# A change to a kernel

A Trainium2 kernel in Tile. Each change is traced through the code before it is run; then its result is given, and at the end why.

## The inputs

From the reference program:

~~~python
D_MODEL = 1024
BATCH = 1
SEQ = 2048
DEPTH = 1
DEC_BATCH = 1
DEC_SEQ = 32
PAST_LEN = 2048
CHUNK = 64
D_MIX = D_MODEL
N_HEADS_ATTN = 8
HEAD_DIM = 64
D_ATTN = N_HEADS_ATTN * HEAD_DIM
D_CONV = D_MIX - D_ATTN
CONV_WIDTH = 3
D_FF = 2816
FFN_CONV_WIDTH = 3
Q_BLOCK = 128
ALPHA = (2 * DEPTH) ** 0.25
BETA = (8 * DEPTH) ** -0.25
LN_EPS = 1e-5
D_IN = 3 * D_ATTN + N_HEADS_ATTN + 3 * D_CONV
SPLITS = [D_ATTN, 2 * D_ATTN, 3 * D_ATTN, 3 * D_ATTN + N_HEADS_ATTN,
          3 * D_ATTN + N_HEADS_ATTN + D_CONV, 3 * D_ATTN + N_HEADS_ATTN + 2 * D_CONV]
kernel_name = "fox_shortconv_convffn_deepnorm_stream_step"
_first_inputs = setup_inputs
_narrow_inputs = setup_inputs
~~~

The reference program's inputs, by name, type and shape:

~~~text
x_prompt: float32 [1, 2048, 1024]
x_sample: float32 [1, 32, 1024]
cache_k: float32 [1, 1, 2048, 8, 64]
cache_v: float32 [1, 1, 2048, 8, 64]
cache_logf: float32 [1, 1, 2048, 8]
state_mix_conv: float32 [1, 1, 2, 512]
state_ffn_conv: float32 [1, 1, 2, 2816]
w_in: float32 [1, 1024, 3080]
b_f: float32 [1, 8]
conv_w: float32 [1, 3, 512]
conv_b: float32 [1, 512]
w_out: float32 [1, 1024, 1024]
ln1_g: float32 [1, 1024]
ln1_b: float32 [1, 1024]
w_up: float32 [1, 1024, 5632]
ffn_conv_w: float32 [1, 3, 2816]
ffn_conv_b: float32 [1, 2816]
w_down: float32 [1, 2816, 1024]
ln2_g: float32 [1, 1024]
ln2_b: float32 [1, 1024]
~~~

## The kernel

This version passes the check below. Parts that the changes do not touch are left out, as marked.

~~~python
from contextlib import ExitStack
import concourse.bass as bass
import concourse.tile as tile
from concourse import mybir
from concourse._compat import with_exitstack
F32 = mybir.dt.float32
F32R = mybir.dt.float32r
BF16 = mybir.dt.bfloat16
AF = mybir.ActivationFunctionType
ALU = mybir.AluOpType
AX = mybir.AxisListType
PSUM = bass.MemoryType.PSUM
DRAM = bass.MemoryType.DRAM
T = 2048
TS = 32
DM = 1024
KD = 8
H = 8
NG = 4
# ... lines 20 to 25 stand in the diff
    return GT + TS if j == 0 else GT
def wide(g):
    return 528 if g == 0 else 512
class Stores:
    def __init__(self, dma):
        self.dma = dma
        self.waiting = []
    def __call__(self, out, in_):
        self.waiting.append((out, in_))
# ... lines 35 to 38 left out
    def take(self, other):
        self.waiting += other.waiting
        other.waiting = []
class Kernel:
# ... lines 43 to 48 left out
    def dma(self, out, in_, eng=None):
        plain = lambda a: a.bitcast(F32) if a.dtype == F32R else a
        (eng or self.nc.sync).dma_start(plain(out), plain(in_))
    def hi(self, out, in_, eng):
# ... lines 53 to 55 left out
        elif eng == "act":
            nc.scalar.copy(out, in_)
        else:
            nc.vector.tensor_copy(out, in_)
    def lo(self, out, in_, hi):
        self.nc.vector.tensor_tensor(out=out, in0=in_, in1=hi.bitcast(F32), op=ALU.subtract)
    def three(self, out, sh, sl, mh, ml, start, stop, **kw):
        mm = self.nc.tensor.matmul
        mm(out, sh, mh, start=start, stop=False, **kw)
        mm(out, sh, ml, start=False, stop=False, **kw)
        mm(out, sl, mh, start=False, stop=stop, **kw)
# ... lines 67 to 90 left out
    def scratch(self, dp):
        t = lambda n, s, d=F32: dp.tile(s, d, name=n)
        self.KS = [t(f"ks{c}", [H, 132, GT]) for c in range(NG)]
        self.VS = [[t(f"vs{c}_{q}", [4, 128, 4, 128]) for q in range(2)] for c in range(NG)]
        self.QH = [t(f"qh{c}", [512, width(c)]) for c in range(NG)]
        self.QL = [t(f"ql{c}", [512, width(c)]) for c in range(NG)]
        self.KSs = [t(f"kss{c}", [H, 132, GT if c < 4 else TS]) for c in range(5)]
        self.VSn = [t(f"vsn{q}", [TS, 4, 128]) for q in range(2)]
        self.MX = [t(f"mx{j}", [4, 128, KD, 128], F32) for j in range(NG)]
        self.MXs = t("mxs", [128, KD, TS], F32)
        self.AX = [t(f"ax{n}", [128, DM], F32) for n in range(16)]
# ... lines 102 to 108 stand in the diff
        for k in range(KD):
            if wide and k >= 2:
                if k % 3 == 2:
                    big = wide.tile([128, 2176], F32, tag="p", bufs=5, name="xw")
                r = big[:, n * ((k + 1) % 3):n * ((k + 1) % 3) + n]
# ... lines 114 to 119 left out
            self.lo(b, r, a)
            self.x.append((a, b))
    def pieces(self, wp):
# ... lines 123 to 125 left out
        self.order = (m(2, 0) + [v0] + m(3, 1) + [v1] + m(4, 5, 8)) * NG + m(6, 7, 9) * NG
        self.wp = wp
        for t, n, b in (("wr", 1056, 2), ("wh", 1152, 3), ("wl", 1152, 3), ("pad", 112, 1)):
            wp.tile([128, n], F32 if t in ("wr", "pad") else F32R, tag=t, bufs=b, name="at" + t)
# ... lines 130 to 132 left out
    def fetch(self, upto):
        wp = self.wp
        for s in range(len(self.halves), min(upto, 2 * len(self.order))):
            src, w = self.order[s // 2]
            cuts = [slice(0, 4)] if s else [slice(0, 1), slice(1, 2), slice(2, 4)]
            r = wp.tile([128, 4, 264], F32, tag="wr", bufs=2, name="wr")[:, :, :w]
            a, b = (wp.tile([128, 1152], F32R, tag=t, bufs=3, name=t)[:, :4 * w].rearrange("p (k c) -> p k c", k=4)
                    for t in ("wh", "wl"))
# ... lines 141 to 150 left out
    def ahead(self):
# ... lines 152 to 154 left out
    def fetch_out(self, upto, tiles=None):
# ... lines 156 to 160 left out
                a, b = (self.wp.tile([128, 1152], F32R, tag=t, bufs=3, name=t)[:, :DM] for t in ("wh", "wl"))
# ... lines 162 to 165 left out
    def product(self, j, w, half, acc):
        sl = slice(128 * half, 128 * half + 128)
        out = []
        for c0, c1 in ([(0, GT)] if j else [(0, 272), (272, 544)]):
            ps = acc()[:, :c1 - c0]
            for k in range(KD):
                (wh, wl), (xh, xl) = w[k], self.x[k]
                self.three(ps, wh[:, sl], wl[:, sl], xh[:, c0:c1], xl[:, c0:c1], k == 0, k == KD - 1)
                if k % 2 and k < KD - 1:
                    yield 1.3 * (c1 - c0) / GT
            out.append((ps, slice(c0, c1)))
        return out
    def outputs(self, banks):
        out = []
        for ps, c in banks:
# ... lines 181 to 186 left out
    def qkv(self, j, pools, acc):
# ... lines 188 to 190 left out
        st = self.stores
# ... lines 192 to 290 left out
        for s in range(6):
            w = self.weights()
            half, what = divmod(s, 3)
            if what < 2:
                for e in range(2):
                    banks = yield from self.product(j, w, e, acc)
# ... lines 297 to 310 left out
    def conv(self, j, half, pools, acc):
# ... lines 312 to 316 left out
        ys = []
        st = self.stores
        for e in range(2):
# ... lines 320 to 327 left out
            banks = yield from self.product(j, w, 0, acc)
# ... lines 329 to 332 left out
            banks = yield from self.product(j, w, 1, acc)
# ... lines 334 to 341 left out
            wd = GT if j else GT + TS + 2
# ... lines 343 to 350 left out
        for e in range(2):
            i, y = 2 * half + e, ys[e]
            st.flush()
            banks = yield from self.product(j, w, e, acc)
# ... lines 355 to 363 left out
        rows, nt = lf.shape[:2]
# ... lines 365 to 368 left out
    def sums(self, ps, s, shift):
        rows, _, nt = s.shape[:3]
        n = ps.shape[1]
        order = [(0, 0)] + [(x, t) for t in range(1, nt) for x in range(2)] + [(1, 0)]
        for m, (x, t) in enumerate(order):
            self.nc.tensor.matmul(ps[:, 128 * t:], s[:, x, t, :], self.tri[:rows, shift:shift + n - 128 * t],
                                  start=(m == 0), stop=(m == len(order) - 1))
    def rows(self, ev, st, c, dst, n):
        a = ev.tile([8, GT + TS], F32R, tag="kh", bufs=2, name="ch")[:, :n]
        b = ev.tile([8, GT + TS], F32R, tag="kl", bufs=2, name="cl")[:, :n]
        self.hi(a, c, "dve")
        self.lo(b, c, a)
        st(dst[:, 128], a)
        st(dst[:, 130], b)
# ... lines 383 to 388 left out
        st = Stores(self.dma)
# ... lines 390 to 407 left out
        st = Stores(self.dma)
# ... lines 409 to 443 left out
        nc.scalar.activation(p, p, AF.Exp, bias=neg, accum_out=tot)
        nc.vector.reciprocal(r, tot)
        nc.gpsimd.tensor_scalar(p, p, r, 1.0, op0=ALU.mult, op1=ALU.mult)
    def attend(self, j, at, mmp, ptp, op):
        nc = self.nc
        st = Stores(self.dma)
        def load(h, j=j):
            q1 = at.tile([128, GT], F32R, tag="q1", bufs=2, name="q1")
            q2 = self.q2[h % 2]
            r = slice(64 * h, 64 * h + 64)
            self.dma(q1, self.QH[j][r, :GT].unsqueeze(1).to_broadcast([64, 2, GT]))
            self.dma(q2[0:64], self.QL[j][r, :GT])
            k1, k2 = [], []
            for c in range(j + 1):
                a = at.tile([128, GT], F32R, tag="k1", bufs=5, name="k1")
                b = at.tile([66, GT], F32R, tag="k2", bufs=5, name="k2")
                self.dma(a, self.KS[c][h, 0:128])
                self.dma(b, self.KS[c][h, 0:132:2])
                k1.append(a)
                k2.append(b)
            return q1, q2, k1, k2
# ... lines 465 to 471 left out
        def scores(h, i, ins):
            q1, q2, k1, k2 = ins
            qs = slice(128 * i, 128 * i + 128)
# ... lines 475 to 478 left out
                s = mmp.tile([128, GT], F32, tag="mm", name=f"s{j}s")[:, :w]
# ... lines 480 to 485 left out
        def values(h, pair, ps, vv):
# ... lines 487 to 489 left out
            def transposed(m):
                last = m == nk // 2 - 1
# ... lines 492 to 507 left out
            for m in range(nk // 2):
                last = m == nk // 2 - 1
# ... lines 510 to 512 left out
                order = [(0, ph), (1, ph), (1, pl), (0, pl)]
                for s, (x, pp) in enumerate(order):
                    kt = 2 * m + x
                    part = last and x == 1
                    oo = o[:, 128:256] if part else o
                    cs = slice(256, 384) if part else slice(256 * x, 256 * x + 256)
# ... lines 519 to 521 left out
            t0 = at.tile([128, 256], F32, tag="ot", bufs=2, name="ot")[:64]
# ... lines 523 to 531 left out
        todo = None
        for h in range(H):
            for pair in range(2):
# ... lines 535 to 545 left out
                todo = values(h, pair, ps, vv)
        yield from todo
        self.stores.take(st)
    def attend_sample(self, qs, ev, at, mmp, ptp):
        nc = self.nc
        self.stores.flush()
        for q in qs:
# ... lines 553 to 556 left out
            for e in range(4):
                bs = slice(32 * e, 32 * e + 32)
# ... lines 559 to 566 left out
                s = mmp.tile([128, GT], F32, tag="mm", name="ss")[:, :w]
# ... lines 568 to 580 left out
            o = mmp.tile([128, 4, 128], F32, tag="mm", name="osm")
            for c in range(5):
# ... lines 583 to 592 left out
                self.lo(pl[:rows, :w], pt[:rows, :w], ph[:rows, :w])
                for b in range(nb):
                    v = ev.tile([128, 4, 128], F32R, tag="vs", bufs=2, name="vvs")[:rows]
                    if c < 4:
# ... lines 597 to 601 left out
                        self.lo(v[:, :, 64:128], f, v[:, :, 0:64])
                    else:
                        self.dma(v, self.VSn[q])
                    bs = slice(128 * b, 128 * b + 128)
                    nc.tensor.matmul(o, ph[:rows, bs], v, start=(c == 0 and b == 0), stop=False)
                    nc.tensor.matmul(o, pl[:rows, bs], v, start=False, stop=(c == 4))
                yield 4
            t0 = at.tile([128, 256], F32, tag="ot", bufs=2, name="ots")[:, :128]
            for e in range(4):
                es = slice(32 * e, 32 * e + 32)
                nc.scalar.copy(t0[es], o[es, e, :])
            t1 = at.tile([128, 256], F32, tag="os", bufs=2, name="oss")[:, :64]
            nc.vector.tensor_tensor(out=t1, in0=t0[:, 0:64], in1=t0[:, 64:128], op=ALU.add)
            pt = ptp.tile([64, 128], F32, tag="pt", name="ptx")
            nc.tensor.transpose(pt, t1, self.ident)
            t2 = at.tile([128, 256], F32, tag="ot", bufs=2, name="ox")[:64, :128]
# ... lines 618 to 632 stand in the diff
        nc.vector.tensor_scalar(v, mv[:, 1:2], EPS, None, op0=ALU.add)
        nc.scalar.sqrt(s, v)
        nc.vector.scalar_tensor_tensor(out=y, in0=y, scalar=mv[:, 0:1], in1=g[:rows], op0=ALU.subtract, op1=ALU.mult)
        nc.vector.reciprocal(r, s)
        nc.vector.tensor_scalar(e, r, r, v, op0=ALU.mult, op1=ALU.mult)
        nc.vector.tensor_scalar(e, e, -0.5, 1.5, op0=ALU.mult, op1=ALU.add)
        nc.vector.tensor_scalar(r, r, e, None, op0=ALU.mult)
        nc.vector.scalar_tensor_tensor(out=out, in0=y, scalar=r, in1=b[:rows], op0=ALU.mult, op1=ALU.add)
    def row(self, n):
        return self.rp.tile([128, 1060], F32, tag="row", bufs=6, name="row")[:, :n]
    def bank(self, pp):
        return pp.tile([128, 2, GT], F32, tag="b", bufs=4, name="b")
    def turn(self, item, ps, st):
        t, x1, rows = item
        pts = []
        for half in range(2):
            pt = ps().rearrange("p (k c) -> p k c", k=4)[:, :, :rows]
            for k in range(4):
                c = GT * half + 128 * k
                self.nc.tensor.transpose(pt[:, k, :], x1[:, c:c + 128], self.ident[:rows, :rows])
            pts.append(pt)
        xt = self.row(DM).rearrange("p (k c) -> p k c", k=KD)[:, :, :rows]
        for half, pt in enumerate(pts):
            self.nc.scalar.copy(xt[:, 4 * half:4 * half + 4], pt)
# ... lines 657 to 659 left out
        elif t < 8:
# ... lines 661 to 668 left out
    def mix(self, ra, sb, pp):
        nc = self.nc
        st = self.mst = Stores(self.dma)
        raw = lambda: ra.tile([128, DM], F32, tag="raw", bufs=3, name="m")
        def load(t, eng=None):
            rows = 128 if t < 16 else TS
            if t < 16:
                m = raw().rearrange("p (k c) -> p k c", k=KD)
                mh, ml = (ra.tile([128, KD, 128], F32R, tag=f"m{x}{t % 2}", bufs=1, name="m" + x) for x in "hl")
            else:
                m = raw().rearrange("p (k c) -> p k c", k=KD)[:, :, :rows]
                r = self.rp.tile([128, 1060], F32R, tag="row", bufs=6, name="ms")[:, :2 * KD * TS]
                r = r.rearrange("p (x k c) -> p x k c", x=2, k=KD)
                mh, ml = r[:, 0], r[:, 1]
            self.dma(m, self.MX[t // 4][t % 4] if t < 16 else self.MXs, eng)
            with self.tc.high_priority(100):
                self.hi(mh, m, "pool")
                self.lo(ml, m, mh)
            return mh, ml, pp.tile([128, DM], F32, tag="mix", bufs=3, name="mix")[:rows]
        def product(ins, half, k):
            mh, ml, ps = ins
            cs = slice(GT * half, GT * half + GT)
            self.three(ps[:, cs], mh[:, k, :], ml[:, k, :], wh[k][:, cs], wl[k][:, cs], k == 0, k == KD - 1)
        def finish(t, ps):
            rows = 128 if t < 16 else TS
            x = self.wp.tile([128, 4, 264], F32, tag="wr", bufs=2, name="x").rearrange("p a b -> p (a b)")[:rows, :DM]
            self.dma(x, self.i["xp"][128 * t:128 * t + 128] if t < 16 else self.i["xs"])
            st.flush()
            y, x1 = self.row(DM)[:rows], self.row(DM)[:rows]
            for _ in self.norm(sb, x1, y, rows, g, be, lambda cs: nc.vector.scalar_tensor_tensor(
                    out=y[:, cs], in0=x[:, cs], scalar=ALPHA, in1=ps[:, cs], op0=ALU.mult, op1=ALU.add)):
                pass
            nc.scalar.mul(y, x1, ALPHA)
            st(self.AX[t] if t < 16 else self.AXs, y)
            return t, x1, rows
        xt = lambda: pp.tile([128, GT], F32, tag="xt", bufs=2, name="pxt")
        first = {16: load(16, nc.scalar)}
        first[0] = load(0, nc.scalar)
        g = ra.tile([128, DM], F32, tag="g1", bufs=1, name="g1")
        be = ra.tile([128, DM], F32, tag="b1", bufs=1, name="b1")
        first[1] = load(1, nc.scalar)
        self.fetch_out(3)
        self.fetch_out(KD, lambda k: [ra.tile([128, DM], F32R, tag=f"wo{x}{k}", bufs=1, name="wo" + x) for x in "hl"])
        ra.tile([128, 64], F32, tag="pad", bufs=1, name="pad")
        wh, wl = zip(*self.out)
# ... lines 714 to 719 left out
        last = None
        for t in [16] + list(range(16)):
# ... lines 722 to 732 left out
            last = finish(t, ins[2])
# ... lines 734 to 737 left out
        self.fw, self.halo, self.state, self.news = t("fw", NF, 4), t("halo", NF, 2), t("state", NF, 2), t("news", NF, 2)
# ... lines 739 to 746 left out
    def split(self, w, src, hi="act"):
        self.hi(w[0], src, hi)
        self.lo(w[1], src, w[0])
    def factors(self, a, b):
        sub = lambda o, x, y: self.nc.vector.tensor_tensor(out=o, in0=x, in1=y, op=ALU.subtract)
        b11, b21, b12, b22 = a[:, 0:4], a[:, 4:8], b[:, 0:4], b[:, 4:8]
        yield "b11", b11
        yield "b21", b21
        yield "b22", b22
        sub(b11, b12, b11)
        yield "t1", b11
        sub(b12, b22, b12)
        yield "t3", b12
        sub(b22, b22, b11)
        yield "t2", b22
        sub(b21, b21, b22)
        yield "t4", b21
    LATE = ("t2", "t3", "t4")
    def pair(self, a, b, cols, st):
        for s, v in self.factors(a, b):
# ... lines 767 to 772 left out
            else:
# ... lines 774 to 776 left out
                self.lo(cols(w[:, 1]), v, cols(w[:, 0]))
    def late(self, s):
        for q in range(2):
            v = self.row(1056).rearrange("p (k c) -> p k c", k=2)
            ks = slice(2 * q, 2 * q + 2)
            self.dma(v, self.TD[s][:, ks])
# ... lines 783 to 795 stand in the diff
                if s in todo:
# ... lines 797 to 803 stand in the diff
        add = lambda o, x, y, op: nc.vector.tensor_tensor(out=o, in0=x, in1=y, op=op)
        part = lambda: self.fp.tile([128, 2, 4, 128], F32R, tag="w", bufs=self.RING, name="wp")
        raw = lambda: self.rp.tile([128, DM], F32, tag="wr", bufs=4, name="wr")
# ... lines 807 to 835 stand in the diff
            return r[:, 0:4], r[:, 4:8], a[:, 0:4], a[:, 4:8]
        def sums(g, f):
            if (g, f) not in S:
                a11, a12, a21, a22 = blocks(g, f)
                s1, s2 = (self.fp.tile([128, 4, 128], F32, tag="s", bufs=2, name="s") for _ in range(2))
                add(s1, a21, a22, ALU.add)
                add(s2, s1, a11, ALU.subtract)
                S[g, f] = s1, s2
            return S[g, f]
        def of(g, f, p):
            a11, a12, a21, a22 = blocks(g, f)
            if p == "p7":
                add(a21, a11, a21, ALU.subtract)
            if p == "p3":
                add(a12, a12, sums(g, f)[1], ALU.subtract)
            return {"p1": lambda: a11, "p2": lambda: a12, "p4": lambda: a22, "p7": lambda: a21, "p3": lambda: a12,
                    "p5": lambda: sums(g, f)[0], "p6": lambda: sums(g, f)[1]}[p]()
        def item(g, f, p):
            v = of(g, f, p)
# ... lines 855 to 862 stand in the diff
        for p, v in (("p1", a11), ("p2", a12)):
            w = as_part(self.rp.tile([128, DM], F32R, tag="wr", bufs=4, name="w" + p))
            self.split([w[:, 0], w[:, 1]], v)
            self.W[0, 0, p] = w
        yield
        w = as_part(self.rp.tile([128, 1060], F32R, tag="row", bufs=6, name="wp5"))
        low = self.row(GT).rearrange("p (a b) -> p a b", a=4)
        add(low, a21, a22, ALU.add)
        self.split([w[:, 0], w[:, 1]], low)
        self.W[0, 0, "p5"] = w
        self.held = 3
        yield
        for g in range(2):
            for f in range(NF + 1):
                todo = ["p1", "p6", "p5", "p2", "p7"] if f else ["p1", "p2", "p5", "p6", "p7"]
                if g == 0 and f == 0:
                    todo = todo[3:]
                elif f < NF:
                    while ("u", g, f) not in R:
                        yield
                    yield 1
                    item(g, f, todo.pop(0))
                if f:
# ... lines 886 to 919 stand in the diff
        while self.cost and most and self.held + self.cost <= self.RING:
            self.held += self.cost
            self.cost = next(self.made, 0)
            most -= 1
    def up(self, g, eb, pp, starts=()):
        nc = self.nc
        n = wide(g)
        cuts = [(0, 264), (264, 528)] if g == 0 else [(0, 512)]
        add = lambda o, x, y, op=ALU.add: nc.vector.tensor_tensor(out=o, in0=x, in1=y, op=op)
        starts = list(starts)
        def bank():
            ps = self.bank(pp)
            return ps[:, :, :264] if g == 0 else ps[:, 0]
        def product(ps, f, p, s, start):
            w, x = self.W.pop((g, f, p)), self.X[s][g]
            for b, (c0, c1) in enumerate(cuts):
                out = ps[:, b] if g == 0 else ps
                for k in range(4):
                    self.three(out, w[:, 0, k], w[:, 1, k], x[:, 0, k, c0:c1], x[:, 1, k, c0:c1],
                               start and k == 0, k == 3, skip_group_check=not start)
            self.held -= 1
        def parts(ps, to, h, off, samples):
            prompt = to[:, off:off + 2 * GT]
            if g:
                return [(ps.rearrange("p (q c) -> p q c", q=4),
                         prompt.rearrange("p (q h c) -> p q h c", q=4, h=2)[:, :, h])]
            return [(ps[:, :, 0:256].rearrange("p b (q c) -> p b q c", q=2),
                     prompt.rearrange("p (b q h c) -> p b q h c", b=2, q=2, h=2)[:, :, :, h]),
                    (ps[:, :, 256:264], to[:, samples + 16 * h:samples + 16 * h + 16].rearrange("p (b c) -> p b c", b=2))]
        w = 2 * GT + (TS + 2 if g == 0 else 0)
        live = {}
        def p1(f):
# ... lines 952 to 960 stand in the diff
        def p2(f):
            e = bank()
            product(e, f, "p2", "b21", True)
            with self.tc.high_priority(60):
                for s, o in parts(e, live[f][1], 0, 2, 2 * GT + 4):
                    add(o, s, o)
        def p6(f):
            a, gt = live[f][:2]
            product(a, f, "p6", "t2", False)
            with self.tc.high_priority(60):
                for s, o in parts(a, gt, 1, 2, 2 * GT + 4):
                    nc.scalar.copy(o, s)
        def p5(f):
            live[f][3] = c = bank()
            product(c, f, "p5", "t1", True)
        def p7(f):
            a, gt, val, c = live[f]
            product(a, f, "p7", "t3", False)
            with self.tc.high_priority(60):
                for s, o in parts(a, val, 1, 0, 2 * GT):
                    nc.scalar.copy(o, s)
            with self.tc.high_priority(60):
                for s, o in parts(c, val, 1, 0, 2 * GT):
                    add(o, s, o)
        def p4(f):
            a, gt, val, c = live[f]
            product(a, f, "p4", "t4", False)
            with self.tc.high_priority(60):
                for s, o in parts(a, val, 0, 0, 2 * GT):
                    nc.scalar.copy(o, s)
        def p3(f):
            a, gt, val, c = live[f]
            product(c, f, "p3", "b22", False)
# ... lines 994 to 1009 stand in the diff
            nc.scalar.activation(z, z, AF.Silu)
        def close(f):
            a, gt, val, z = live.pop(f)
# ... lines 1013 to 1019 stand in the diff
                steps.append(lambda: p1(f))
            if f:
                steps += [lambda: p4(f - 1), lambda: p3(f - 1)]
            late = f == 0
            if f < NF:
                steps += [lambda: p2(f)] if late else [lambda: p6(f)]
            if f:
                steps.append(lambda: taps(f - 1))
            if f < NF:
                steps.append(lambda: p5(f))
            if f:
                steps.append(lambda: gate(f - 1))
            if f < NF:
                steps += [lambda: p6(f)] if late else [lambda: p2(f)]
            if f:
                steps.append(lambda: close(f - 1))
            if f < NF:
                steps.append(lambda: p7(f))
            for s in steps:
# ... lines 1039 to 1045 stand in the diff
            self.dma(self.o["ffns"], self.news)
# ... lines 1047 to 1119 stand in the diff
        tc, nc = self.tc, self.nc
        with ExitStack() as top:
            cp = top.enter_context(tc.tile_pool(name="const", bufs=1))
            self.constants(cp)
            self.scratch(top.enter_context(tc.tile_pool(name="scratch", bufs=1, space=DRAM)))
            wst = ExitStack()
            wpool = lambda nm, **kw: wst.enter_context(tc.tile_pool(name=nm, **kw))
            with ExitStack() as st:
# ... lines 1128 to 1132 left out
                acon.tile([128, 48], F32, tag="pad", bufs=1, name="pad")
                ev.tile([128, 16], F32, tag="pad", bufs=1, name="pad")
# ... lines 1135 to 1143 left out
                mmp = pool("mm", 4, space=PSUM)
                ptp = pool("pt", 3, space=PSUM)
                op = pool("op", 1, space=PSUM)
                acc = lambda: mmp.tile([128, GT], F32, tag="mm", name=f"pm")
                qkv = lambda j: self.qkv(j, pools, acc)
                conv = lambda j, half: self.conv(j, half, pools, acc)
                sample = lambda q: self.attend_sample([q], ev, at, mmp, ptp)
# ... lines 1151 to 1154 left out
                merge([(114, [attend(2)]), (150, [qkv(3), together([(44, [sample(0)]), (48, [conv(3, 0)])])])])
                merge([(165, [attend(3)]), (178, [conv(0, 1), together([(44, [sample(1)]), (60, [conv(1, 1), conv(2, 1)])]), conv(3, 1)])])
# ... lines 1157 to 1165 left out
            self.W, self.made, self.held, self.cost = {}, self.left(), 0, None
            right = lambda st: lambda nm, **kw: opened(st)(nm, side="right", **kw)
            with ExitStack() as st:
                pool = right(st)
                last = self.mix(pool("mix"), pool("norm1"), opened(st)("mixp", space=PSUM))
# ... lines 1171 to 1182 stand in the diff
                self.mst.flush()
            def norms():
                self.dma(self.g2, self.i["ln2_g"].to_broadcast([128, DM]))
                self.dma(self.b2, self.i["ln2_b"].to_broadcast([128, DM]))
            lates = [lambda s=s: self.late(s) for s in self.LATE]
            self.up(0, fp, pp, lates[:1] + [self.more] + lates[1:] + [turn, norms])
            self.down(0, fp, pp)
            self.up(1, fp, pp)
            self.down(1, fp, pp)
def together(streams):
    state = [[0.0, total, iter(gens), None] for total, gens in streams]
    while state:
        s = min(state, key=lambda s: s[0] / max(s[1], 1))
        try:
            if s[3] is None:
                s[3] = next(s[2])
            cost = next(s[3])
            s[0] += cost
            yield cost
        except StopIteration:
            try:
                s[3] = next(s[2])
            except StopIteration:
                state.remove(s)
def merge(streams):
    for _ in together(streams):
        pass
def layout(a):
# ... lines 1211 to 1215 left out
    tiles = lambda m: m.reshape(KD, 128, -1).transpose(1, 0, 2)
# ... lines 1217 to 1220 left out
    mm = [two(q, 0), two(q, 1), two(k, 0), two(k, 1)]
# ... lines 1222 to 1225 left out
    state = lambda s, n: s.reshape(2, n, 128).transpose(2, 1, 0)
# ... lines 1227 to 1266 left out
def kernel(**inputs):
# ... lines 1268 to 1272 left out
    ins = {n: nc.dram_tensor(f"in_{n}", x.shape, mybir.dt.from_np(x.dtype), kind="ExternalInput").ap()
# ... lines 1274 to 1280 left out
    state = lambda m: m.reshape(1, 1, 2, -1)
# ... lines 1282 to 1295 left out
~~~

## The check

Each version is built for the chip and then run in the instruction-level simulator with its race detector on. The run must end, and the outputs must be finite and agree with the reference within bounds. A version can fail by a data race, a semaphore race, a deadlock, NaN or inf, wrong values, a read of memory that it has not written, or a refusal by the build. The simulator fills memory that was never written with NaN and refuses most reads of bytes that still belong to an earlier tile. Tile gives a tile its slot at its first write; tiles of one tag take their slots in the order in which the code first writes them, while other ready work may be reordered; a deadlock over slots is found when the kernel is built.

## Change 1, to the kernel above

~~~diff
--- before.py
+++ after.py
@@ -20,6 +20,8 @@
 GT = 512
 FF = 2816
 NF = 22
+NK = 11
+PAIRED = [f // 2 + NK * (f % 2) for f in range(NF)]
 ALPHA = 2.0 ** 0.25
 EPS = 1e-5
 def width(j):
@@ -102,7 +104,10 @@
         self.AXs = t("axs", [TS, DM], F32)
         self.XT = t("xt", [KD, 128, 2, GT], F32)
         self.TD = {n: t("td" + n, [128, 4, wide(0)], F32) for n in self.LATE}
-        self.ACT = [[t(f"act{g}_{f}", [128, 2 * wide(g)], F32) for f in range(NF)] for g in range(2)]
+        self.V = [[[t(f"v{n}{g}_{k}", [128, c], F32) for n, c in (("a", 1024), ("b", 1024), ("s", 1024), ("d", 512))]
+                   for k in range(NK)] for g in range(2)]
+        self.VM = t("vm", [128, NF, TS], F32)
+        self.TW = [t(f"tw{k}", [128, 4, GT], F32) for k in range(NK)]
     def load_x(self, j, xp, wide=None):
         n = width(j)
         self.x = []
@@ -618,15 +623,16 @@
             nc.vector.tensor_copy(t2, pt)
             for e in range(4):
                 self.dma(self.MXs[64 * (e % 2):64 * (e % 2) + 64, 2 * q + e // 2, :], t2[:, 32 * e:32 * e + 32])
-    def norm(self, sp, out, y, rows, g, b, parts):
-        nc = self.nc
-        st = sp.tile([128, 2, 6], F32, tag="st", bufs=2, name="st")[:rows]
+    def norm(self, sp, out, y, rows, g, b, parts, order=(0, 1), deep=2):
+        nc = self.nc
+        st = sp.tile([128, 2, 6], F32, tag="st", bufs=deep, name="st")[:rows]
+        for c in order:
+            cs = slice(GT * c, GT * c + GT)
+            if parts:
+                parts(cs)
+            nc.vector.bn_stats(st[:, c, :], y[:, cs])
+            yield
         mv = sp.tile([128, 2], F32, tag="mv", bufs=2, name="mv")[:rows]
-        for c in range(2):
-            cs = slice(GT * c, GT * c + GT)
-            parts(cs)
-            nc.vector.bn_stats(st[:, c, :], y[:, cs])
-        yield
         nc.vector.bn_aggr(mv, st.rearrange("p a b -> p (a b)"))
         w = sp.tile([128, 4], F32, tag="sw", bufs=2, name="sw")[:rows]
         v, s, r, e = (w[:, c:c + 1] for c in range(4))
@@ -783,13 +789,15 @@
             self.split([self.X[s][0][:, x, ks] for x in range(2)], v)
     def build(self):
         for k in range(4):
-            r = self.row(1024).rearrange("p (r c) -> p r c", r=2)
-            q = self.row(1024).rearrange("p (r c) -> p r c", r=2)
+            r = self.fp.tile([128, 1060], F32, tag="z", bufs=1, name="r")[:, :2 * GT].rearrange("p (r c) -> p r c", r=2)
+            q = [self.fp.tile([128, 4, 128], F32, tag="s", bufs=2, name="q").rearrange("p a b -> p (a b)")
+                 for _ in range(2)]
             self.dma(r, self.XT[k])
-            self.dma(q, self.XT[k + 4])
+            for x in range(2):
+                self.dma(q[x], self.XT[k + 4][:, x])
             yield
             sub = lambda o, x, y: self.nc.vector.tensor_tensor(out=o, in0=x, in1=y, op=ALU.subtract)
-            b11, b12, b21, b22 = r[:, 0], r[:, 1], q[:, 0], q[:, 1]
+            b11, b12, b21, b22 = r[:, 0], r[:, 1], q[0], q[1]
             src = {"b11": b11, "b21": b21, "b22": b22, "t1": b11, "t3": b12, "t2": b22, "t4": b21}
             todo = {"t1": (b12, b11), "t3": (b22, b12), "t2": (b22, b11), "t4": (b21, b22)}
             for s in self.SETS:
@@ -797,7 +805,26 @@
                     sub(src[s], *todo[s])
                 self.split([self.X[s][1][:, x, k] for x in range(2)], src[s])
                 yield
-    DOWN = [[[0, 1, 2], [3, 4, 5], [6, 7, 16]], [[8, 9, 10, 11], [12, 13, 14, 15]]]
+    DOWN = ("p2", "p1", "p5", "p6", "p3", "p7", "p4")
+    def steps(self, g):
+        out = []
+        sample = iter(range(NF if g == 0 else 0))
+        for p in self.DOWN:
+            for k in range(NK):
+                out.append(("d", g, p, k))
+                for f in [f for f, _ in zip(sample, range((0, 3, 3, 3, 3, 2)[min(k, 5)]))]:
+                    out.append(("s", f))
+        return out
+    def sources(self, g, p, k):
+        wd = lambda r, c: self.i["w_down"][128 * (k + NK * r):128 * (k + NK * r) + 128, GT * c:GT * c + GT]
+        a, b, s, d = self.V[g][k]
+        tw = self.TW[k]
+        half = lambda v, h: v.rearrange("p (q h c) -> p q h c", q=4, h=2)[:, :, h]
+        return {"p1": (half(a, 0), wd(0, 0)), "p7": (half(a, 1), tw[:, 1]),
+                "p2": (half(b, 0), wd(1, 0)), "p4": (half(b, 1), tw[:, 2]),
+                "p5": (s[:, 0:GT].rearrange("p (q c) -> p q c", q=4), tw[:, 0]),
+                "p6": (s[:, GT:].rearrange("p (q c) -> p q c", q=4), tw[:, 3]),
+                "p3": (d.rearrange("p (q c) -> p q c", q=4), wd(1, 1))}[p]
     RING = 9
     def left(self):
         nc = self.nc
@@ -807,29 +834,34 @@
         loads = []
         for g in range(2):
             loads += [("u", g, f) for f in range(NF)]
-            loads += [("d", g, gi, f) for gi in range(len(self.DOWN[g])) for f in range(NF)]
+            loads += self.steps(g)
         R = {}
         def load(key):
-            r, a = raw(), raw()
+            r = raw()
             if key[0] == "u":
-                f = key[2]
+                a = raw()
+                f = PAIRED[key[2]]
                 self.dma(r, self.i["w_g"][f].rearrange("p a b -> p (a b)"))
                 self.dma(a, self.i["w_val"][f].rearrange("p a b -> p (a b)"))
+                R[key] = r, a
+            elif key[0] == "s":
+                f = key[1]
+                self.dma(r, self.i["w_down"][128 * f:128 * f + 128])
+                R[key] = r
             else:
-                _, g, gi, f = key
-                tiles = self.DOWN[g][gi]
-                n = 128 * len([t for t in tiles if t < 16])
-                t0 = 128 * (tiles[0] - 8 * g)
-                self.dma(r, self.i["w_down"][128 * f:128 * f + 128])
-                self.dma(a[:, :n], self.ACT[g][f][:, t0:t0 + n])
-                if 16 in tiles:
-                    self.dma(a[:, n:n + TS], self.ACT[g][f][:, 2 * GT:])
-            R[key] = r, a
+                x, w = self.sources(*key[1:])
+                self.dma(r[:, :GT].rearrange("p (q c) -> p q c", q=4), x)
+                self.dma(r[:, GT:], w)
+                R[key] = r
         queue = iter(loads)
-        def more():
-            k = next(queue, None)
-            if k:
-                load(k)
+        ahead = [next(queue)]
+        free = [4]
+        def more(n=0):
+            free[0] += n
+            while ahead[0] and free[0] >= (2 if ahead[0][0] == "u" else 1):
+                free[0] -= 2 if ahead[0][0] == "u" else 1
+                load(ahead[0])
+                ahead[0] = next(queue, None)
         S = {}
         def blocks(g, f):
             r, a = (x.rearrange("p (a b) -> p a b", a=8) for x in R["u", g, f])
@@ -855,8 +887,9 @@
             w = part()
             self.split([w[:, 0], w[:, 1]], v)
             self.W[g, f, p] = w
-        self.more = more
+        self.more = lambda: more(2)
         as_part = lambda w: w[:, :DM].rearrange("p (x a b) -> p x a b", x=2, a=4)
+        free[0] -= 2
         more()
         yield
         a11, a12, a21, a22 = blocks(0, 0)
@@ -886,34 +919,35 @@
                     for p in ("p4", "p3"):
                         yield 1
                         item(g, f - 1, p)
-                    more()
                     R.pop(("u", g, f - 1))
                     S.pop((g, f - 1))
+                    more(2)
                 if f < NF:
                     for p in todo:
                         yield 1
                         item(g, f, p)
-            for gi, tiles in enumerate(self.DOWN[g]):
-                n = 128 * len([t for t in tiles if t < 16])
-                for f in range(NF):
-                    yield 3
-                    if (gi, f) != (0, 0):
-                        more()
-                    r, a = R.pop(("d", g, gi, f))
+            if g == 0:
+                sm, self.gated = [], False
+            for key in self.steps(g):
+                if key[0] == "s" and not len(sm):
+                    while not self.gated:
+                        yield
+                    m = raw()[:, :NF * TS].rearrange("p (f c) -> p f c", f=NF)
+                    self.dma(m, self.VM)
+                    for q in range(2):
+                        v = self.fp.tile([128, DM], F32R, tag="yx", bufs=2, name="sm")[:, :NK * 2 * TS]
+                        v = v.rearrange("p (f x c) -> p f x c", f=NK, x=2)
+                        self.split([v[:, :, 0], v[:, :, 1]], m[:, NK * q:NK * q + NK])
+                        sm += [v[:, f] for f in range(NK)]
+                yield 2
+                r = R.pop(key)
+                parts = []
+                for h in range(2):
                     v = part().rearrange("p x a b -> p x (a b)")
-                    if 16 in tiles:
-                        self.split([v[:, 0, :n], v[:, 1, :n]], a[:, :n])
-                        self.split([v[:, 0, n:n + TS], v[:, 0, n + TS:n + 2 * TS]], a[:, n:n + TS])
-                    else:
-                        self.split([v[:, 0, :n], v[:, 1, :n]], a[:, :n])
-                    ws = []
-                    for h in range(2):
-                        w = part().rearrange("p x a b -> p x (a b)")
-                        self.split([w[:, 0], w[:, 1]], r[:, GT * h:GT * h + GT])
-                        ws.append(w)
-                    self.W["d", g, gi, f] = v, ws
-            if g == 0:
-                more()
+                    self.split([v[:, 0], v[:, 1]], r[:, GT * h:GT * h + GT])
+                    parts.append(v)
+                self.W[key] = (sm[key[1]], parts) if key[0] == "s" else parts
+                more(1)
     def refill(self, most=100):
         if self.cost is None:
             self.cost = next(self.made)
@@ -952,9 +986,9 @@
             a, gt, val = bank(), self.row(1060), self.row(2 * n)
             live[f] = [a, gt, val, None]
             product(a, f, "p1", "b11", True)
-            nc.vector.tensor_copy(gt[:, 0:2], self.halo[:, f])
+            nc.vector.tensor_copy(gt[:, 0:2], self.halo[:, PAIRED[f]])
             if g == 0:
-                nc.vector.tensor_copy(gt[:, 2 * GT + 2:2 * GT + 4], self.state[:, f])
+                nc.vector.tensor_copy(gt[:, 2 * GT + 2:2 * GT + 4], self.state[:, PAIRED[f]])
             with self.tc.high_priority(60):
                 for s, o in parts(a, gt, 0, 2, 2 * GT + 4):
                     nc.scalar.copy(o, s)
@@ -994,16 +1028,16 @@
             with self.tc.high_priority(60):
                 for s, o in parts(c, gt, 1, 2, 2 * GT + 4):
                     add(o, s, o)
-            nc.vector.tensor_copy(self.halo[:, f], gt[:, 2 * GT:2 * GT + 2])
+            nc.vector.tensor_copy(self.halo[:, PAIRED[f]], gt[:, 2 * GT:2 * GT + 2])
             if g == 0:
-                nc.vector.tensor_copy(self.news[:, f], gt[:, 2 * GT + TS + 2:2 * GT + TS + 4])
+                nc.vector.tensor_copy(self.news[:, PAIRED[f]], gt[:, 2 * GT + TS + 2:2 * GT + TS + 4])
             z = eb.tile([128, 1060], F32, tag="z", bufs=1, name="z")[:, :w]
             live[f][3] = z
-            nc.scalar.activation(z, gt[:, 0:w], AF.Identity, bias=self.fw[:, f, 3:4], scale=self.fw[:, f, 0:1])
+            nc.scalar.activation(z, gt[:, 0:w], AF.Identity, bias=self.fw[:, PAIRED[f], 3:4], scale=self.fw[:, PAIRED[f], 0:1])
         def taps(f):
             a, gt, val, z = live[f]
             for tap in (1, 2):
-                nc.vector.scalar_tensor_tensor(out=z, in0=gt[:, tap:tap + w], scalar=self.fw[:, f, tap:tap + 1],
+                nc.vector.scalar_tensor_tensor(out=z, in0=gt[:, tap:tap + w], scalar=self.fw[:, PAIRED[f], tap:tap + 1],
                                                in1=z, op0=ALU.mult, op1=ALU.add)
         def gate(f):
             z = live[f][3]
@@ -1013,7 +1047,42 @@
             add(val[:, :2 * GT], val[:, :2 * GT], z[:, :2 * GT], ALU.mult)
             if g == 0:
                 add(val[:, 2 * GT:], val[:, 2 * GT:], z[:, 2 * GT + 2:], ALU.mult)
-            self.dma(self.ACT[g][f], val)
+                self.dma(self.VM[:, PAIRED[f]], val[:, 2 * GT:])
+            if f % 2:
+                sums(f // 2, self.even_val, val)
+            else:
+                self.even_val = val
+        pool = lambda o, x, y, op: nc.gpsimd.tensor_tensor(out=o, in0=x, in1=y, op=op)
+        extra = lambda: eb.tile([128, DM], F32, tag="yx", bufs=2, name="yx")
+        later = []
+        def after(n, fn):
+            later.append([n, fn])
+        def sums(k, va, vb):
+            half = lambda v, h: v[:, :2 * GT].rearrange("p (q h c) -> p q h c", q=4, h=2)[:, :, h]
+            a, b, c, d = self.V[g][k]
+            a11, a21, a12, a22 = half(va, 0), half(va, 1), half(vb, 0), half(vb, 1)
+            self.dma(b, vb[:, :2 * GT])
+            ss = extra()
+            s1, s2 = (ss[:, GT * x:GT * x + GT].rearrange("p (q c) -> p q c", q=4) for x in range(2))
+            pool(s1, a21, a22, ALU.add)
+            pool(a21, a11, a21, ALU.subtract)
+            pool(s2, s1, a11, ALU.subtract)
+            pool(a12, a12, s2, ALU.subtract)
+            after(3, lambda: self.dma(a, va[:, :2 * GT]))
+            after(3, lambda: self.dma(c, ss))
+            after(5, lambda: self.dma(d.rearrange("p (q c) -> p q c", q=4), a12))
+        def weight_sums(x):
+            k, cs = x // 2, slice(256 * (x % 2), 256 * (x % 2) + 256)
+            t = extra().rearrange("p (b c) -> p b c", b=4)
+            for r in range(2):
+                rows = 128 * (k + NK * r)
+                self.dma(t[:, 2 * r:2 * r + 2],
+                         self.i["w_down"][rows:rows + 128].rearrange("p (h c) -> p h c", h=2)[:, :, cs])
+            pool(t[:, 0], t[:, 1], t[:, 0], ALU.subtract)
+            pool(t[:, 1], t[:, 3], t[:, 1], ALU.subtract)
+            pool(t[:, 3], t[:, 3], t[:, 0], ALU.subtract)
+            pool(t[:, 2], t[:, 2], t[:, 3], ALU.subtract)
+            after(4, lambda: self.dma(self.TW[k][:, :, cs], t))
         for f in range(NF + 1):
             steps = []
             if f < NF:
@@ -1039,7 +1108,17 @@
                 s()
                 if starts:
                     starts.pop(0)()
+                for x in later:
+                    x[0] -= 1
+                for x in [x for x in later if not x[0]]:
+                    later.remove(x)
+                    x[1]()
                 self.refill()
+            if g == 0 and 0 < f:
+                weight_sums(f - 1)
+        for x in later:
+            x[1]()
+        self.gated = True
         if g:
             self.dma(self.o["ffnp"], self.halo)
         else:
@@ -1047,73 +1126,119 @@
     def down(self, g, sb, pp):
         nc = self.nc
         build = self.build() if g == 0 else iter(())
-        for gi, tiles in enumerate(self.DOWN[g]):
-            rows = lambda t: 128 if t < 16 else TS
-            n = 128 * len([t for t in tiles if t < 16])
-            banks = {}
-            last = g == 1 and gi == 1
-            head = 2 if gi == 0 else 0
-            tail = 3 if last else 2
-            def add(t, f):
-                v, ws = self.W["d", g, gi, f]
-                if t not in banks:
-                    banks[t] = self.bank(pp)
-                ah, al = v[:, 0], v[:, 1]
-                start, stop = f == 0, f == NF - 1
-                for h in range(2):
-                    wh, wl = ws[h][:, 0], ws[h][:, 1]
-                    ps = banks[t][:, h]
-                    if t < 16:
-                        ts = slice(128 * tiles.index(t), 128 * tiles.index(t) + 128)
-                        self.three(ps, ah[:, ts], al[:, ts], wh, wl, start, stop)
-                    else:
-                        steps = [(2 * TS, wh), (TS, wl)]
-                        for rr, ww in (reversed(steps) if stop else steps):
-                            nc.tensor.matmul(ps[:rr], ah[:, n:n + rr], ww,
-                                             start=start and rr > TS, stop=stop and rr > TS)
-            def free(f):
-                self.W.pop(("d", g, gi, f))
-                self.held -= 3
+        spare = lambda: sb.tile([128, DM], F32, tag="yx", bufs=2, name="y")
+        self.K = {}
+        y = {}
+        todo = []
+        def residual(t, tile):
+            y[t] = tile[:128 if t < 16 else TS]
+            self.dma(y[t], self.AX[t] if t < 16 else self.AXs)
+        def finish(t, order):
+            rows = 128 if t < 16 else TS
+            norm = self.norm(sb, y[t], y[t], rows, self.g2, self.b2, None, order, 6)
+            yield from norm
+            self.dma(self.o["y"][128 * t:128 * t + 128] if t < 16 else self.o["ys"], y[t])
+            y.pop(t)
+        def work():
+            while todo:
+                try:
+                    next(todo[0])
+                    return
+                except StopIteration:
+                    todo.pop(0)
+        def take(s, h, c):
+            def of(q):
+                o = y[8 * g + 2 * q + h][:, GT * c:GT * c + GT]
+                with self.tc.high_priority(60):
+                    nc.vector.tensor_tensor(out=o, in0=self.K[s][q], in1=o, op=ALU.add)
+            return of
+        def banks():
+            b = [self.bank(pp) for _ in range(2)]
+            return [b[q // 2][:, q % 2] for q in range(4)]
+        def sample(f):
+            m, ws = self.W.pop(("s", f))
+            start, stop = f == 0, f == NF - 1
+            both = m.rearrange("p x c -> p (x c)")
+            for h in range(2):
+                steps = [(2 * TS, both, 0), (TS, m[:, 0], 1)]
+                for rr, mm, x in (reversed(steps) if stop else steps):
+                    nc.tensor.matmul(small[:rr, h], mm, ws[h][:, x], start=start and x == 0, stop=stop and x == 0)
+            self.held -= 2
+            self.refill()
+        def product(p, s, start, each, head=0, tail=0):
+            if start:
+                self.K[s] = banks()
+            def add(q, k):
+                v, w = self.W["d", g, p, k]
+                qs = slice(128 * q, 128 * q + 128)
+                self.three(self.K[s][q], v[:, 0, qs], v[:, 1, qs], w[:, 0], w[:, 1],
+                           start and k == 0, k == NK - 1, skip_group_check=not start)
+            def free(k):
+                self.W.pop(("d", g, p, k))
+                self.held -= 2
                 self.refill()
-            for t in tiles:
-                for f in range(head):
-                    add(t, f)
-            for f in range(head):
-                free(f)
-            for f in range(head, NF - tail):
-                for t in tiles:
-                    add(t, f)
-                free(f)
-                if gi:
+                work()
+                if p != "p2":
                     next(build, None)
-            todo = iter(())
-            for t in tiles:
-                for f in range(NF - tail, NF):
-                    add(t, f)
-                if t == tiles[-1]:
-                    for f in range(NF - tail, NF):
-                        free(f)
-                m = rows(t)
-                y = self.row(DM)[:m]
-                self.dma(y, self.AX[t] if t < 16 else self.AXs)
-                ps = banks[t].rearrange("p a b -> p (a b)")
-                def total(cs, t=t, m=m, y=y, ps=ps):
-                    if t == 16:
-                        lo = self.row(GT)[:TS]
-                        nc.scalar.copy(lo, ps[TS:2 * TS, cs])
-                        nc.vector.tensor_tensor(out=y[:, cs], in0=lo, in1=y[:, cs], op=ALU.add)
-                    nc.vector.tensor_tensor(out=y[:, cs], in0=ps[:m, cs], in1=y[:, cs], op=ALU.add)
-                def close(t=t, m=m, y=y, total=total):
-                    norm = self.norm(sb, y, y, m, self.g2, self.b2, total)
-                    next(norm)
-                    yield
-                    next(norm, None)
-                    self.dma(self.o["y"][128 * t:128 * t + 128] if t < 16 else self.o["ys"], y)
-                c = close()
-                next(c)
-                next(todo, None)
-                todo = c
-            next(todo, None)
+            for q in range(4):
+                for k in range(head):
+                    add(q, k)
+            for k in range(NK - tail):
+                if k >= head:
+                    for q in range(4):
+                        add(q, k)
+                if k >= head - 1:
+                    for x in range(head if k == head - 1 else 1):
+                        free(k - (head - 1 - x) if k == head - 1 else k)
+                        if p == "p2" and g == 0:
+                            while [w for w in self.W if w[0] == "s"]:
+                                sample(min(w[1] for w in self.W if w[0] == "s"))
+            for q in range(4):
+                for k in range(NK - tail, NK):
+                    add(q, k)
+                if q == 3:
+                    for k in range(NK - tail, NK):
+                        free(k)
+                each(q)
+        if g == 0:
+            small = pp.tile([128, 2, GT], F32, tag="b", bufs=4, name="bs")
+        for q in range(4):
+            residual(8 * g + 2 * q, self.row(DM))
+        product("p2", "b", True, take("b", 0, 0), head=2)
+        if g == 0:
+            residual(16, self.row(DM))
+            low = self.row(DM)[:TS]
+            for h in range(2):
+                cs = slice(GT * h, GT * h + GT)
+                nc.scalar.copy(low[:, cs], small[TS:2 * TS, h])
+                nc.vector.tensor_tensor(out=y[16][:, cs], in0=small[:TS, h], in1=y[16][:, cs], op=ALU.add)
+            nc.vector.tensor_tensor(out=y[16], in0=low, in1=y[16], op=ALU.add)
+            todo.append(finish(16, (0, 1)))
+        product("p1", "a", True, take("a", 0, 0), head=2 if g == 0 else 0)
+        for q in range(4):
+            residual(8 * g + 2 * q + 1, self.row(DM) if q < 2 else spare())
+        product("p5", "b", True, take("b", 1, 1))
+        product("p6", "a", False, take("a", 0, 1))
+        product("p3", "b", False, take("b", 0, 1))
+        todo += [finish(8 * g + 2 * q, (0, 1)) for q in range(4)]
+        product("p7", "a", False, take("a", 1, 1), tail=2)
+        ends = [finish(8 * g + 2 * q + 1, (1, 0)) for q in range(4)]
+        firsts = iter(ends)
+        def first():
+            for e in firsts:
+                next(e)
+                yield
+        todo.append(first())
+        last = take("a", 1, 0)
+        def end(q):
+            last(q)
+            next(ends[q])
+            if q:
+                for _ in ends[q - 1]:
+                    pass
+        product("p4", "a", False, end, head=2, tail=4)
+        for _ in ends[3]:
+            pass
         for _ in build:
             pass
     def run(self):
@@ -1171,12 +1296,13 @@
             wst.close()
             self.fp = fp = right(top)("feed")
             pp = opened(top)("feedp", space=PSUM)
+            fp.tile([128, DM], F32, tag="yx", bufs=2, name="yx")
             fp.tile([128, 1060], F32, tag="z", bufs=1, name="z")
             fp.tile([128, 4, 128], F32, tag="s", bufs=2, name="s")
             self.refill()
             self.open_sets(fp, self.LATE)
             self.g2, self.b2 = (fp.tile([128, DM], F32, name=nm) for nm in ("g2", "b2"))
-            fp.tile([128, 176], F32, tag="pad", bufs=1, name="pad")
+            fp.tile([128, 112], F32, tag="pad", bufs=1, name="pad")
             def turn():
                 ps = self.bank(pp)
                 self.turn(last, lambda it=iter(range(2)): ps[:, next(it)], self.mst)
~~~

### Trace

1. Hunks in order.
- Constants: `NK = 11` and `PAIRED`.
- Scratch: `ACT` is replaced by DRAM tiles `V`, `VM`, `TW`.
- `norm`: takes `order` and `deep`, and yields per half.
- `build`: moves from `row` tiles to tags `z` and `s`.
- `DOWN` is replaced; `steps` and `sources` are new.
- `left`: loads on tag `wr` are counted by `free`. It makes two `w` parts per down item, and sample parts through two `yx` tiles.
- `up`: indexes by `PAIRED`. `sums` and `weight_sums` run on gpsimd, with DMAs delayed through `later`.
- `down`: seven products over PSUM tag `b`, plus `small` for the sample rows.
- `run`: a `yx` tile is added and the pad shrinks from 176 to 112.

2. `PAIRED`: f=0 gives 0, f=1 gives 11, f=2 gives 1, f=21 gives 21. Pair k therefore holds tiles k and k+11. Weights, halo, state, news and fw all use `PAIRED[f]`. `sources` reads `w_down` rows `k + NK * r`, so the indices agree.

3. Is the algebra right? `sums` gives s1=a21+a22, a21:=a11-a21, s2=s1-a11, a12:=a12-s2. `weight_sums` gives t0=w12-w11, t1=w22-w12, t3=w22-t0, t2=w21-t3. `sources` pairs p5 with `tw[:, 0]`, p7 with 1, p4 with 2 and p6 with 3. The results are C11=p1+p2, C12=p1+p6+p5+p3, C21=p1+p6+p7+p4 and C22=p1+p6+p7+p5. The `take` calls add exactly these: "b" 0,0; "a" 0,0; "b" 1,1; "a" 0,1; "b" 0,1; "a" 1,1; "a" 1,0. `self.dma(b, vb...)` is issued before a12 is overwritten. The prompt algebra holds.

4. Gpsimd operands: `pool(...)` touches only `val` rows and `yx` tiles, all in SBUF. The PSUM page forbids only PSUM operands there, so these are legal.

5. Can `row` (6 slots) jam with `even_val` kept? The `after(3)` entry made at close(e+1) is decremented in that same step and again after p7, and fires after p1(e+3). The live rows then are val e, val e+1, gt and val of e+2, and gt e+3, which is five. Val e+3 is first written later. It fits.

6. Are the DRAM tiles written before they are loaded? Popping u20 and u21 in `left` frees four `wr` slots for p2 k=0, p2 k=1 and sample loads. These need `b` of pairs 0 and 1, written at close(1) and close(3). For g=1 the run-ahead reaches about k=8, whose `b` was stored at close(17). The `a`, `s` and `d` tiles of `V`, and `TW`, are loaded after the `later` flush. That order is in the code.

7. DRAM names: `t(f"v{n}{g}_{k}")` with n="s" makes `vs0_0`, `vs0_1`, `vs1_0` and `vs1_1`, the names of four `VS` tiles. `VS` is last used in attention, before `sums` writes.

8. `gated`: the generator sets it False once p3 of f=21 is made, and `up(0)` sets it True at its end. Its bare `yield` gives cost None, which `refill` retries. The tile `m = raw()` is outside the `free` count. An earlier `wr` tile can still be released by its own split, which does not need `m`, so no cycle follows.

9. PSUM tag `b`, 4 tiles of two banks: `small` plus two for "b" makes three. "a" takes one more and then the slot of `small`, whose reads are emitted before p1. This holds.

10. Which sample keys does `steps(0)` make? The line is `for f in [f for f, _ in zip(sample, range((0, 3, 3, 3, 3, 2)[min(k, 5)]))]`. `zip` advances its first argument before it finds the second one exhausted, and `sample` is one shared iterator, so an element is lost on each call that ends this way.
- k=0: `range(0)`. `zip` takes 0 from `sample`, then stops; f=0 is dropped.
- k=1: yields 1, 2, 3, then takes 4 and drops it.
- k=2: yields 5, 6, 7 and drops 8.
- k=3: yields 9, 10, 11 and drops 12.
- k=4: yields 13, 14, 15 and drops 16.
- k=5: yields 17, 18 and drops 19.
- k=6: yields 20, 21 and then `range` ends with nothing left to take.

The keys are therefore 16 of 22; 0, 4, 8, 12, 16 and 19 are missing. Both callers, `loads` and the loop in `left`, call the same method, so there is no KeyError and nothing hangs over it.

11. What does `sample` do with that? `start, stop = f == 0, f == NF - 1`. The `while` in `product` takes the smallest sample in `self.W`, which is first f=1. Its matmul is `nc.tensor.matmul(small[:rr, h], mm, ws[h][:, x], start=start and x == 0, ...)`, so start=False. Since f=0 never comes, no matmul on `small` carries start in either bank. f=21 does carry stop.

12. Which bytes does that touch? The first write of `small` gets a `b` slot, and all four were used by `up(0)` banks of two halves. Those matmuls set the written-bits on the columns they wrote. Per the Trainium skill's PSUM page, a matmul without the first flag adds where the bit is set. For g=0 `up` wrote only columns 0 to 263 of each bank, so there it adds onto an earlier tile's sum; elsewhere the result depends on bits left by still earlier users. The accumulate is thus a read of another tile's data. Nor does this call pass `skip_group_check`, which `product` sets when its argument `start` is False. Even were it let through, rows 0 to 63 would lack six terms and `ys` would be wrong.

13. Could anything clear it first? `small` has no memset and no other writer; its only readers are `nc.scalar.copy(low[:, cs], small[TS:2 * TS, h])` and the adds. Nothing closes this.

14. Remaining places. `build` advances after each free outside p2, 66 times against 32 needed, so `X[s][1]` is ready. The `yx` tiles of `sm` end with the samples, before `spare()`. `st` with `deep=6` covers four `ends` held open together.

15. Weighing: the dropped f=0 is certain on every schedule, and is met in `down(0)` at the first sample product. The forecast is a failure on the first unstarted accumulate into `small`, as a read of an earlier tile's PSUM data. The next likely form is wrong sample outputs, if such an accumulate is tolerated, and after that a refusal by the group check.

Verdict before the run: it reads memory that it has not written, or goes out of bounds (chance of passing: 4 in 100).

### Result

The version read memory that it had not written, or went out of bounds.

~~~text
RuntimeError: Attempt to read data for psum tensor bs_20316 (id: 959) accessed memory that's potentially conflicting with
  - b_20008 (line 650, 
~~~

## Trying a fix

Steps 10 to 12 found this. `bs_20316` (id 959) is `small`, accumulated into without a start because f=0 was dropped; `b_20008` is an earlier `bank` tile still owning bytes there, and line 650, where the message is cut, belongs to its entry. Swapping the arguments of `zip` restores all 22 keys.

~~~diff
--- before.py
+++ after.py
@@ -813,5 +813,5 @@
             for k in range(NK):
                 out.append(("d", g, p, k))
-                for f in [f for f, _ in zip(sample, range((0, 3, 3, 3, 3, 2)[min(k, 5)]))]:
+                for _, f in zip(range((0, 3, 3, 3, 3, 2)[min(k, 5)]), sample):
                     out.append(("s", f))
         return out
~~~

With the range first, no sample is lost: k=1 to 4 give 12 keys and k=5 to 9 give ten, so f=0 starts both banks and f=21 stops them before p2 ends. Six more loads and twelve more parts enter the rings, one key replacing each freed one, so four keys still fit in nine parts. The untested algebra and epilogue after p2 are the remaining risk; the recount finds them sound. Chance of passing: 84 in 100.

The patched version passed the check.

The pass confirms that the dropped keys set off the fault, and that the epilogue and the algebra which the failure hid hold in the simulator; the patched version was not run on a chip. The patch cures the fault: it adds no wait and gives up no overlap and no part of the change. A separate sample counter in `steps` would also do. Forcing a start on f=1 would not, since the missing terms would stay out.

## Why change 1 failed

The rule is Python's: `zip` draws from its arguments left to right, so a shared iterator placed first loses an element whenever a later argument ends the call. Before the change tile 16 ran through every f below `NF`, so f=0 always came with its start.

A chip would be harmed. By the Trainium skill's PSUM page, a matmul without the first flag adds wherever the written-bit is set, so stale sums would enter `ys`, which would also lack six tiles of the contraction (not run).

The trace in hindsight. The forecast before the first run was right. Step 10 decided it by running the iterator by hand, and its keys recount to 16 with the six named ones lost. Only its line for k=6 names the wrong end: `zip` asks `sample` first and finds it empty, so `range` is not asked again; no key changes by that. Steps 11 and 13 hold too, and carry that to `small`.

Step 12 is false in "elsewhere the result depends on bits left by still earlier users". Every `up` bank opens with `start` true, in p1, p2 or p5, and the PSUM page has that clear the whole bank's bits, so the first sample matmul would overwrite columns 264 to 511.

Step 14's "32 needed" assumes seven entries in `SETS`, whose definition is not printed.

The first result settles the doubt about the group check: it was not what stopped the run. The patched version's pass leaves steps 5 to 9 without a fault in the simulator.

To carry over. When a change deals out work with `zip` over a shared iterator, check which argument is drawn first and list the keys by hand, above all the one whose index sets a matmul's `start`.
